# A change to a kernel

A Trainium2 kernel in raw Bass. Each change is traced through the code before it is run; then its result is given, and at the end why.

## The inputs

From the reference program:

~~~python
D_MODEL = 1024
BATCH = 1
SEQ = 512
DEPTH = 1
HEAD_DIM = 64
MIX_WIDTH = D_MODEL
NSA_WIDTH = MIX_WIDTH // 2
DSA_WIDTH = MIX_WIDTH - NSA_WIDTH
NSA_HEADS = NSA_WIDTH // HEAD_DIM
NSA_KV_HEADS = 2
NSA_KV_W = NSA_KV_HEADS * HEAD_DIM
DSA_HEADS = DSA_WIDTH // HEAD_DIM
DSA_KV_HEADS = 2
DSA_KV_W = DSA_KV_HEADS * HEAD_DIM
IDX_HEADS = 4
IDX_DIM = 64
CMP_BLOCK = 32
CMP_STRIDE = 16
CMP_HIDDEN = 256
SEL_BLOCK = 64
SEL_TOPN = 16
WINDOW = 512
DSA_TOPK_MAX = 256
ROPE_THETA = 10000.0
EPS = 1e-6
Q_BLOCK = 128
SEL_Q_BLOCK = 64
NEG = -1e30
FORCE = 1e6
ATTN_SCALE = HEAD_DIM ** -0.5
IN_WIDTHS = (NSA_WIDTH, NSA_KV_W, NSA_KV_W, NSA_KV_W, NSA_KV_W, NSA_KV_W, NSA_KV_W,
             3 * NSA_HEADS, NSA_WIDTH,
             DSA_WIDTH, DSA_KV_W, DSA_KV_W, IDX_HEADS * IDX_DIM, IDX_DIM, IDX_HEADS, DSA_WIDTH)
IN_COLS = sum(IN_WIDTHS)
DEPTH_2 = 2
CTX_LEN = 256
GRID_W = 64
N_MOD = 9
GROUP_W = 256
MIX_W = 4 * GROUP_W
FNET_HEADS = 4
FNET_HD = GROUP_W // FNET_HEADS
def setup_inputs(seed=0):
    out = dict(first_inputs(seed))
    for name, value in second_inputs(seed + 1).items():
        if name != "x":
            out[name + "_2"] = value
    return out
def setup_inputs(seed=0):
    import zlib
    import numpy as np
    out = dict(_drawn_inputs(seed))
    spreads = {}
    factors = {'norm_gain': 8.0,
     'nsa_q_gain': 8.0,
     'nsa_kc_gain': 30.849,
     'nsa_ks_gain': 8.0,
     'nsa_kw_gain': 8.0,
     'cmp_pe_k': 8.0,
     'cmp_k_b1': 29.246,
     'cmp_pe_v': 11.666,
     'cmp_v_b1': 64.0,
     'dsa_q_gain': 8.0,
     'dsa_k_gain': 8.0,
     'ctx_2': 200.0,
     'c_ctx_2': 66.968,
     'g_q_2': 200.0,
     'w_uq_2': 23.048,
     'g_kv_2': 200.0,
     'g_sgu_2': 200.0,
     'b_sgu_2': 200.0,
     's_pool_2': 175.488,
     'g_ffn2_2': 115.296,
     'b_ada_2': 5.333,
     'g_ffn1_2': 8.0,
     'w13_ffn1_2': 5.049,
     'w2_ffn1_2': 5.227,
     'g_mix_2': 19.602,
     'w_fnet_2': 64.0,
     'w_sgu_2': 3.789,
     'w_pool_2': 3.756,
     'w_ukv_2': 8.0}
    for name, (base, spread) in spreads.items():
        noise = np.random.default_rng([zlib.crc32(name.encode()), seed]).standard_normal(out[name].shape)
        drawn = base * np.exp(spread * noise) if base else spread * noise
        out[name] = jnp.asarray(drawn.astype(out[name].dtype))
    for name, factor in factors.items():
        out[name] = (out[name] * factor).astype(out[name].dtype)
    return out
~~~

## The kernel

This version passes the check below. Parts that the changes do not touch are left out, as marked.

~~~python
from contextlib import ExitStack, contextmanager
from itertools import count
import concourse.bass as bass
from concourse import mybir
P = 128
SERIAL = count()
F32 = mybir.dt.float32
F32R = mybir.dt.float32r
ALU = mybir.AluOpType
ACT = mybir.ActivationFunctionType
AX_X = mybir.AxisListType.X
D = 1024
# ... lines 13 to 15 left out
HD = 64
# ... lines 17 to 38 left out
COL_TILES = [("kc", 0), ("vc", 0), ("qi", 0), ("qi", 2), ("ki", 0), ("ks", 0), ("kw", 0), ("k_d", 0)]
# ... lines 40 to 145 left out
def start(c, dram):
    nc = c.nc
    c.hT = c.sb("hT", [P, KT, TOK])
    c.ident = c.sb("ident", [P, P])
# ... lines 150 to 154 left out
    c.PS = c.ctx.enter_context(nc.psum_tensor("PS", [P, 8, 512], F32))
# ... lines 156 to 159 left out
    with nc.Block() as block:
        @block.sync
        def _(sp):
            sp.dma_start(c.ident[:], dram["identity"]).then_inc(const_in.sem, 16)
# ... lines 164 to 169 left out
class Operand:
# ... lines 171 to 178 left out
    def first_use(self):
        first, self.made = not self.made, True
        return first
# ... lines 182 to 304 left out
def project_rows(c, ring, x, w, col0, n_cols, tiles, out, after=None, beside=None, share=None):
# ... lines 306 to 316 left out
    def bank(s, j):
# ... lines 318 to 320 left out
    with nc.Block() as block:
# ... lines 322 to 352 left out
        def _(dve):
            ch = c.dve.on(dve)
            def evac(i):
# ... lines 356 to 358 left out
                for j in range(len(ts)):
                    last = nc.vector.tensor_copy(out[:, t0 + j, a:a + m], bank(s, j)[:, 0:m])
# ... lines 361 to 384 left out
        def _(pe):
            def products_of(i, k, js):
# ... lines 387 to 389 left out
                for j in js:
                    tok = slice(ts[j] * P, (ts[j] + 1) * P)
                    for xt, wt, start in ((hi, whi, k == 0), (hi, wlo, False), (lo, whi, False)):
                        last = nc.tensor.matmul(bank(s, j)[:, 0:m], xt[:, k, tok], wt[:, k, 0:m], start=start,
# ... lines 394 to 424 left out
def load_first(c, ring, x, dram, after):
# ... lines 426 to 429 left out
    with scope(nc) as sb:
# ... lines 431 to 433 left out
        with nc.Block() as block:
# ... lines 435 to 460 left out
            def _(pe):
                for n in range(2 * QT):
                    t, half = n // 2, n % 2
                    pe.wait_ge(scaled, t + 1)
                    for j in range(4):
                        k = 4 * half + j
                        last = nc.tensor.transpose(c.PS[:, n % 8, j * P:(j + 1) * P], rows[:, t, k * P:(k + 1) * P], c.ident[:])
# ... lines 468 to 491 left out
def project_first(c, sb, ring, x, T, Q, KK, KL, Vx, rows, dram):
# ... lines 493 to 524 left out
    with nc.Block() as block:
# ... lines 526 to 651 left out
        def _(pe):
            def products_of(i, k):
                s = s0 + i
                for j in range(2):
                    whi, wlo = (t[:, s % 2, :].rearrange("p (j k n) -> p j k n", j=2, k=KT)[:, j, k, :] for t in (ring.hi, ring.lo))
                    for wt, xt, first, end in ((whi, hi, k == 0, False), (whi, lo, False, False), (wlo, hi, False, k == KT - 1)):
                        last = nc.tensor.matmul(col_bank(s, j), wt, xt[:, k, :], start=first, stop=end)
                return last
            def rows_of(i, t):
# ... lines 661 to 664 left out
                for k in range(KT):
                    for xt, wt, first, end in ((hi, whi, k == 0, False), (hi, wlo, False, False), (lo, whi, False, k == KT - 1)):
                        last = nc.tensor.matmul(row_bank(s, t)[:, 0:m], xt[:, k, tok], wt[:, k, 0:m], start=first, stop=end)
# ... lines 668 to 690 left out
def compress(c, T, KKc, KLc, Vc, dram, share):
# ... lines 692 to 698 left out
    with scope(nc) as sb:
# ... lines 700 to 706 left out
        S = room[:, 0:4 * SEQ].rearrange("p (i g n) -> p i g n", i=2, g=GROUPS)
# ... lines 708 to 713 left out
        with nc.Block() as block:
# ... lines 715 to 735 left out
            def _(pe):
# ... lines 737 to 755 left out
                for g in range(GROUPS):
                    last = nc.tensor.transpose(c.PS[:, 6, g * CMP_PAD:(g + 1) * CMP_PAD], R2[:, g].rearrange("p a d -> p (a d)"), c.ident[0:CMP_PAD, 0:CMP_PAD])
# ... lines 758 to 872 left out
def attend_first(c, sb, rows, O, Q, KK, KL, KKc, KLc, Vx, Vc, scores, sc_at, tri, dram, share):
# ... lines 874 to 890 left out
    gates = sb("gates", [P, QT, 3 * HEADS])
    co, tmp = sb("co", [P, 2, HEADS]), sb("o_tmp", [P, 2, HEADS, HD])
    top = sb("top", [P, 8])
    first, row_first = [0], [0]
    for u in units:
        first.append(first[-1] + GROUPS * u.tiles)
        row_first.append(row_first[-1] + u.row_items)
    items = [(i, g, kt) for i, u in enumerate(units) for g in range(GROUPS) for kt in range(u.tiles)]
    rows_of = [[("row", i, j) for j in range(u.row_items)] for i, u in enumerate(units)] + 3 * [[]]
    order = rows_of[0] + rows_of[1] + [("max", 0, 0)] + rows_of[2] + [("max", 1, 0)]
    for i in range(n_units - 2):
        order += [("max", i + 2, 0)] + rows_of[i + 3]
    place = {x: n for n, x in enumerate(order)}
    def bank(kind, i, j=0):
        return place[kind, i, j] % 2
    def wait_bank(pe, kind, i, j=0):
        n = place[kind, i, j]
        if n < 2:
            return
        what, ip, jp = order[n - 2]
        if what == "row":
            pe.wait_ge(maxed, row_first[ip] + jp + 1)
        else:
            pe.wait_ge(moved, ip + 1)
    def o_bank(i, g):
        return 4 + 2 * (i % 2) + g
    with nc.Block() as block:
        @block.sync
        def _(sp):
            sp.dma_start(negeye[:], dram["neg_eye"]).then_inc(tabs, 16)
            sp.dma_start(cneg[:], dram["cmp_neg"]).then_inc(tabs, 16)
            for i in range(n_units):
                share.load(sp, i)
            ring = Ring(c)
            ring.load_ahead(sp, c.step, cols_step(ring, dram["w_out"], ALL_TILES))
        @block.tensor
        def _(pe):
            def row(i, j):
                u = units[i]
                tok = slice(u.t * P, (u.t + 1) * P)
                wait_bank(pe, "row", i, j)
                b = bank("row", i, j)
                if u.branch == "cmp":
                    for h in range(HEADS):
                        last = nc.tensor.matmul(c.PS[:, b, h * CMP_PAD:(h + 1) * CMP_PAD], Q[:, u.head0 + h, tok], KKc[:, h // PER_GROUP, :],
                                                start=True, stop=True)
                else:
                    last = nc.tensor.matmul(c.PS[:, b, 0:u.keys], Q[:, u.head0 + j, tok], KK[:, u.kv + j // PER_GROUP, 0:u.keys],
                                            start=True, stop=True)
                last.then_inc(rowed, 1)
            def turn(i):
                wait_bank(pe, "max", i)
                pe.wait_ge(maxed, row_first[i + 1])
                for g in range(GROUPS):
                    last = nc.tensor.transpose(c.PS[0:68, bank("max", i), g * P:(g + 1) * P], Mx[:, i % 3, g, :], c.ident[:])
                last.then_inc(turned, 1)
            def score(n):
                i, g, kt = items[n]
                u = units[i]
                tok = slice(u.t * P, (u.t + 1) * P)
                heads = slice(u.head0 + PER_GROUP * g, u.head0 + PER_GROUP * (g + 1))
                keys = slice(0, CMP_PAD) if u.branch == "cmp" else slice(kt * P, (kt + 1) * P)
                k_hi, k_lo = (KKc[:, g, keys], KLc[0:68, g, keys]) if u.branch == "cmp" else (KK[:, u.kv + g, keys], KL[0:68, u.kv + g, keys])
                out = c.PS[0:CMP_PAD if u.branch == "cmp" else P, 2 + n % 2, :]
                if n >= 2:
                    pe.wait_ge(expd, n - 1)
                if g == 0 and kt == 0:
                    pe.wait_ge(copied, i + 1)
                    pe.wait_ge(spread, i + 1)
                    pe.wait_ge(rounded, 1)
                mask = None
                if u.branch == "cmp":
                    mask = cnegr[:, u.t, :]
                elif u.branch == "dsa" and u.t > 0:
                    if g == 0 and kt == 0:
                        pe.wait_ge(picked, u.t)
                    mask = chosen_mask[:, sc_at[u.t] + kt * P:sc_at[u.t] + (kt + 1) * P]
                elif kt == u.t:
                    mask = trir[:]
                nc.tensor.matmul(out, k_hi, Q[:, heads, tok], start=True, stop=False)
                if mask is not None:
                    nc.tensor.matmul(out, mask, identr[:, None, :].to_broadcast([P, PER_GROUP, P]), start=False, stop=False)
                nc.tensor.matmul(out, k_lo, QR[0:68, i % 3, PER_GROUP * g:PER_GROUP * (g + 1), :], start=False, stop=True).then_inc(scored, 1)
            def weigh(n):
                i, g, kt = items[n]
                u = units[i]
                pe.wait_ge(expd, n + 1)
                if g == 0 and kt == 0 and i >= 2:
                    pe.wait_ge(finished, i - 1)
                for h in range(PER_GROUP):
                    if u.branch == "cmp":
                        e, v = E[0:CMP_PAD, n % 3, h * P:(h + 1) * P], Vc[0:CMP_PAD, g, :]
                    else:
                        e, v = E[:, n % 3, h * P:(h + 1) * P], Vx[:, kt, u.kv + g, :]
# ... lines 985 to 999 stand in the diff
                if i + 3 < n_units:
                    k = units[i + 3].row_items
                    for j in range(m * k // last, (m + 1) * k // last):
                        row(i + 3, j)
            weigh(len(items) - 1)
        @block.scalar
        def _(act):
            def copy_q(i):
                u = units[i]
                tok = slice(u.t * P, (u.t + 1) * P)
                if i >= 3:
                    act.wait_ge(scored, first[i - 2])
                for half in range(2):
                    last = nc.scalar.activation(QR[0:HD, i % 3, half:HEADS:2, :], Q[half * HD:(half + 1) * HD, u.head0 + half:u.head0 + HEADS:2, tok].bitcast(F32),
                                                ACT.Copy)
                last.then_inc(copied, 1)
            def move(i):
                act.wait_ge(turned, i + 1)
                if i >= 2:
                    act.wait_ge(spread, i - 1)
                nc.scalar.activation(Rv[64:68, i % 2, :, :], c.PS[64:68, bank("max", i), 0:GROUPS * P].rearrange("p (g q) -> p g q", g=GROUPS),
                                     ACT.Copy).then_inc(moved, 1)
            def exp(n):
                i, g, kt = items[n]
                u = units[i]
                k = CMP_PAD if u.branch == "cmp" else P
                act.wait_ge(scored, n + 1)
                if n >= 3:
                    act.wait_ge(weighed, n - 2)
                nc.scalar.activation(E[0:k, n % 3, :], c.PS[0:k, 2 + n % 2, :], ACT.Exp, scale=SCALE).then_inc(expd, 1)
            act.wait_ge(tabs, 32)
            nc.scalar.activation(identr[:], c.ident[:], ACT.Copy)
            nc.scalar.activation(trir[:], tri[:, SEQ - P:SEQ], ACT.Copy)
            nc.scalar.activation(cnegr[:], cneg[:], ACT.Copy).then_inc(rounded, 1)
            nc.scalar.activation(gates[:], rows[:, :, ROFF["gate"]:ROFF["gate"] + 3 * HEADS], ACT.Sigmoid).then_inc(gated, 1)
            for t in range(QT):
                z = rows[:, t, ROFF["z_n"]:ROFF["z_n"] + D]
                nc.scalar.activation(z, z, ACT.Silu).then_inc(z_ready, 1)
            for i in range(2):
                copy_q(i)
                move(i)
            for n, (i, g, kt) in enumerate(items):
                exp(n)
                if n == first[i] and i + 2 < n_units:
                    copy_q(i + 2)
                    move(i + 2)
        @block.gpsimd
        def _(pool):
            steps = [0]
            def done(ins):
                ins.then_inc(added, 1)
                steps[0] += 1
            def spread_max(i):
                pool.wait_ge(moved, i + 1)
                pool.wait_ge(tabs, 32)
                if i >= 3:
                    pool.wait_ge(scored, first[i - 2])
                if steps[0]:
                    pool.wait_ge(added, steps[0])
                for g in range(GROUPS):
                    last = nc.gpsimd.tensor_tensor(QR[64:68, i % 3, PER_GROUP * g:PER_GROUP * (g + 1), :],
                                                   Rv[64:68, i % 2, g, None, :].to_broadcast([4, PER_GROUP, P]),
                                                   negeye[64:68, :, None].to_broadcast([4, PER_GROUP, P]), ALU.mult)
                last.then_inc(spread, 1)
                pool.wait_ge(spread, i + 1)
            def add(i):
                u = units[i]
                if u.branch == "cmp":
                    return
                pool.wait_ge(finished, i + 1)
                pool.wait_ge(z_ready, QT)
                at, z_at = (512, ROFF["z_d"]) if u.branch == "dsa" else (0, ROFF["z_n"])
                dst, z = O[:, u.t, at:at + 512], rows[:, u.t, z_at:z_at + 512]
                new = tmp[:, i % 2].rearrange("p h d -> p (h d)")
                if u.branch == "dsa":
                    done(nc.gpsimd.tensor_tensor(dst, new, z, ALU.mult))
                else:
                    done(nc.gpsimd.tensor_tensor(dst, dst, new, ALU.add))
                    pool.wait_ge(added, steps[0])
                if u.branch == "win":
# ... lines 1080 to 1089 left out
        def _(dve):
            ch = c.dve.on(dve)
            def maxes(i):
# ... lines 1093 to 1095 left out
                for j in range(u.row_items):
                    dve.wait_ge(rowed, row_first[i] + j + 1)
                    ps = c.PS[:, bank("row", i, j), 0:u.keys]
                    if u.branch == "cmp":
                        ps = c.PS[:, bank("row", i, j), 0:HEADS * CMP_PAD].rearrange("p (h c) -> p h c", h=HEADS)
# ... lines 1101 to 1119 left out
            def finish(i):
                u = units[i]
                dve.wait_ge(weighed, first[i + 1])
                ps = c.PS[:, o_bank(i, 0):o_bank(i, 0) + 2, 0:4 * 66].rearrange("p g (h d) -> p g h d", h=PER_GROUP)
# ... lines 1124 to 1165 left out
def attend(c, sb, tag, units, s_banks, pt_banks, out_banks, finish, between=None, chosen=None, share=None):
# ... lines 1167 to 1173 left out
    S = sb("at_s_" + tag, [P, 2, most])
# ... lines 1175 to 1178 left out
    first = [0]
    for u in units:
        first.append(first[-1] + len(u.pieces))
# ... lines 1182 to 1185 left out
    with nc.Block() as block:
# ... lines 1187 to 1192 left out
        def _(pe):
# ... lines 1194 to 1201 left out
            def turn(p):
# ... lines 1203 to 1206 left out
                for j in range(n):
                    last = nc.tensor.transpose(c.PS[:, pt_banks[p % NPT], j * P:(j + 1) * P], E[:, i % 3, (a + j) * P:(a + j + 1) * P],
                                               c.ident[:])
                last.then_inc(turned.sem, 1)
            def weigh(p):
# ... lines 1212 to 1217 left out
                bank = out_banks[u.group % n_out]
                width = u.v[a].shape[1]
                for j in range(n):
                    last = nc.tensor.matmul(c.PS[:, bank, u.at:u.at + width], PT[:, p % NPT, j * P:(j + 1) * P], u.v[a + j],
# ... lines 1222 to 1225 left out
            for i in range(len(units)):
                if i + 2 < len(units):
                    score(i + 2)
                for p in range(first[i], first[i + 1]):
# ... lines 1230 to 1235 left out
        def _(act):
            def exp(i):
                u = units[i]
                act.wait_ge(masked.sem, b[masked] + i + 1)
                if i >= 3:
                    act.wait_ge(turned.sem, b[turned] + first[i - 2])
# ... lines 1242 to 1252 left out
            for i in range(len(units)):
                for p in range(first[i], first[i + 1]):
# ... lines 1255 to 1259 left out
        def _(dve):
# ... lines 1261 to 1282 left out
            for i in range(len(units)):
                for p in range(first[i], first[i + 1]):
# ... lines 1285 to 1296 left out
                if i >= 1 and units[i - 1].group != units[i].group:
                    dve.wait_ge(weighed.sem, b[weighed] + first[ends[g] + 1])
# ... lines 1299 to 1308 left out
def project_cols(c, ring, x, w, tiles, spans, drain, after=None, wide=None, refill=None):
# ... lines 1310 to 1324 left out
    with nc.Block() as block:
# ... lines 1326 to 1381 left out
        def _(pe):
            def products_of(i, k):
                s = s0 + i
                pe.wait_ge(ring.split, s + 3)
                for j, (_, width, *_) in enumerate(steps[i]):
                    _, whi, wlo = views(s, j)
                    for wt, xt, first, end in ((whi, hi, k == 0, False), (whi, lo, False, False), (wlo, hi, False, k == KT - 1)):
                        for n, (a, e) in enumerate(spans_of(i, j)):
                            last = nc.tensor.matmul(ps(s, j, n, width), wt[:, k, 0:width], xt[:, k, a:e], start=first, stop=end)
# ... lines 1391 to 1403 left out
def turn_rows(c, tiles, n_tok_tiles, out, ring=None, refill=None):
# ... lines 1405 to 1408 left out
    with nc.Block() as block:
# ... lines 1410 to 1415 left out
        def _(pe):
            for n, (j, a, e) in enumerate(items):
                if n >= 4:
                    pe.wait_ge(split.sem, b[split] + n - 3)
                for t in range(a, e):
                    last = nc.tensor.transpose(c.PS[:, n % 4, (t - a) * P:(t - a + 1) * P], tiles[j](t), c.ident[:])
# ... lines 1422 to 1466 left out
class AdaShare:
    def __init__(self, ada, s, bufs, product, shares, finish, earlier=None):
# ... lines 1469 to 1472 left out
        self.first = ada.at
# ... lines 1474 to 1490 left out
    def vector(self, dve, ch, i):
        ada, nc = self.ada, self.ada.nc
        for n in self.of(i):
            if n == self.first:
# ... lines 1495 to 1497 left out
            if n > self.first:
# ... lines 1499 to 1549 left out
class Refill:
# ... lines 1551 to 1565 left out
    def bank(self, n):
        return self.c.PS[:, 2 * (n % 4) + 1, :]
    def tensor(self, pe, i, s):
        pe.wait_ge(self.loaded[i % 2], 32 * (i // 2 + 1))
        for n, blocks in self.items(i):
            if n >= 4:
                pe.wait_ge(self.moved, n - 3)
            for j, t, at in blocks:
                last = self.c.nc.tensor.transpose(self.bank(n)[:, at * P:(at + 1) * P], self.rows[:, i % 2, t, j * P:(j + 1) * P],
                                                  self.c.ident[:])
            last.then_inc(self.turned, 1)
    def scalar(self, act, i):
        for n, blocks in self.items(i):
            act.wait_ge(self.turned, n + 1)
            q = n % 3
            if q < 2:
                dst, src = self.c.hT[:, 2 * i + q, 0:SEQ], self.bank(n)
            else:
                dst, src = self.c.hT[:, 2 * i:2 * i + 2, SEQ:TOK], self.bank(n).rearrange("p (j n) -> p j n", j=2)
# ... lines 1585 to 1605 left out
class Deferred(Operand):
# ... lines 1607 to 1635 left out
    def root(self, act, bank):
        act.wait_ge(self.summed.sem, self.b[self.summed] + 1)
        for a, e in self.spans:
            last = self.c.nc.scalar.activation(self.inv[:, a:e], self.c.PS[:, bank + a // 512, 0:e - a], ACT.Sqrt, bias=self.c.eps[:])
        last.then_inc(self.rooted.sem, 1)
    def sums(self, pe, bank):
        pe.wait_ge(self.added.sem, self.b[self.added] + KT - 1)
        for a, e in self.spans:
            last = self.c.nc.tensor.matmul(self.c.PS[:, bank + a // 512, 0:e - a], self.c.ones[:], self.inv[:, a:e], start=True, stop=True)
# ... lines 1645 to 1666 left out
def ffn(c, sb, ring, x, w13, w2, gates, spans, tag, after=None, shares=None, finish=()):
# ... lines 1668 to 1706 left out
    with nc.Block() as block:
# ... lines 1708 to 1731 left out
        def _(pe):
            def up_products(i):
                q = (s0 + i) % 2
                pe.wait_ge(ring.split, s0 + i + 3)
                for w in range(2):
                    for k in range(KT):
# ... lines 1738 to 1740 left out
                        for wt, xt, first, end in ((whi, hi, k == 0, False), (whi, lo, False, False), (wlo, hi, False, k == KT - 1)):
                            for m, a, e in pieces:
                                last = nc.tensor.matmul(c.PS[:, 4 * q + 2 * w + m, 0:e - a], wt, xt[:, k, a:e], start=first, stop=end)
# ... lines 1744 to 1748 left out
            for s1, n, f0, nf, is_up in phases():
                if not is_up:
                    pe.wait_ge(h_split.sem, hs0 + f0 + nf - 1)
                with pe.Fori(1 if s1 == s0 else 0, n // 2) as i:
                    for s, half, q, k in two(s1, i):
                        pe.wait_ge(ring.split, s + 3)
                        pe.wait_ge(ring.drained, s + 1)
                        for w in range(2):
                            n_k = KT if is_up else nf
                            for kk in range(n_k):
# ... lines 1759 to 1767 left out
                                for wt, xt, first, end in ((whi, xhi, kk == 0, False), (whi, xlo, False, False),
                                                           (wlo, xhi, False, kk == n_k - 1)):
                                    for m, a, e in cuts:
                                        last = nc.tensor.matmul(c.PS[:, 4 * q + 2 * w + m, 0:e - a], wt, xt[:, a:e],
                                                                start=first, stop=end)
# ... lines 1773 to 1921 left out
class RankNorms:
# ... lines 1923 to 1936 left out
    def roots(self, act):
        act.wait_ge(self.summed.sem, self.b[self.summed] + 2)
        for rows, y, spans, rank, gain, sq, inv, banks in self.jobs:
            for (a, e), bank in zip(spans, banks):
                last = self.c.nc.scalar.activation(inv[:, a:e], self.c.PS[0:rows, bank, 0:e - a], ACT.Sqrt, bias=self.c.eps[0:rows],
                                                   scale=1.0 / rank)
            last.then_inc(self.rooted.sem, 1)
    def tensor(self, pe, i):
        if i > 0:
            return
        for m, (rows, y, spans, rank, gain, sq, inv, banks) in enumerate(self.jobs):
            pe.wait_ge(self.squared.sem, self.b[self.squared] + m + 1)
            for (a, e), bank in zip(spans, banks):
                for j in range(sq.shape[1]):
                    last = self.c.nc.tensor.matmul(self.c.PS[0:rows, bank, 0:e - a], self.c.ones1[0:rows, 0:rows], sq[:, j, a:e],
# ... lines 1952 to 1965 left out
def attention_mixer(c, l, spans, cqT, ckvT, krT, mixf, dram, gt):
    nc = c.nc
    n_out = spans[-1][1]
    with scope(nc) as sb:
# ... lines 1970 to 1985 left out
        with scope(nc) as tmp:
# ... lines 1987 to 1996 left out
            with nc.Block() as block:
# ... lines 1998 to 2002 left out
                def _(pe):
                    loads.wait(pe)
                    for i, (what, h, n, a, e) in enumerate(items):
                        if i >= 6:
                            pe.wait_ge(taken.sem, t0 + i - 5)
                        bank = c.PS[:, i % 6, :]
                        if what in ("q", "qs"):
                            wt = w_uq if what == "q" else w_uqs
                            for j in range(2):
                                last = nc.tensor.matmul(bank[0:QKW, 0:e - a], wt[:, j, h * QKW:(h + 1) * QKW], cqT[:, j, a:e],
                                                        start=(j == 0), stop=(j == 1))
                        elif what == "k":
                            last = nc.tensor.matmul(bank[0:QK_NOPE, 0:e - a], w_ukv[:, h, 0, :], ckvT[:, 0, a:e], start=True, stop=True)
                        else:
                            last = nc.tensor.matmul(bank[:, 0:MH * V_HD], ckvT[:, 0, a:e], w_ukv[:, :, 1, :], start=True, stop=True)
# ... lines 2018 to 2022 left out
                def _(dve):
# ... lines 2024 to 2030 left out
                    for i, (what, h, n, a, e) in enumerate(items):
                        bank = c.PS[:, i % 6, :]
                        dve.wait_ge(made.sem, m0 + i + 1)
                        if what == "q" and n == 0:
                            nc.vector.tensor_tensor(A[:], bank[0:QKW, 0:SEQ], cosT[:], ALU.mult).then_inc(taken.sem, 1)
                            dve.wait_ge(taken.sem, t0 + i + 1)
                        elif what == "qs":
                            nc.vector.tensor_tensor(B[:], bank[0:QKW, 0:SEQ], sinT[:], ALU.mult).then_inc(taken.sem, 1)
                            dve.wait_ge(taken.sem, t0 + i + 1)
                            ch.link(nc.vector.tensor_tensor(qT[:, h, 0:SEQ], A[:], B[:], ALU.add))
                        elif what == "q":
                            nc.vector.tensor_copy(qT[:, h, a:e], bank[0:QKW, 0:e - a]).then_inc(taken.sem, 1)
                        elif what == "k":
                            nc.vector.tensor_copy(kT[0:QK_NOPE, h, a:e], bank[0:QK_NOPE, 0:e - a]).then_inc(taken.sem, 1)
                            nc.vector.tensor_copy(kT[rope, h, a:e], kr[rope, a:e])
                        else:
                            nc.vector.tensor_copy(V[:, n, :], bank[:, 0:MH * V_HD]).then_inc(taken.sem, 1)
# ... lines 2048 to 2130 left out
        self.S = [sb("pool_s%d" % w, [P, 2 if w < 8 else 1, ZL]) for w in (2, 4, 8, 16)]
# ... lines 2132 to 2147 left out
        for i, S in enumerate(self.S):
# ... lines 2149 to 2251 left out
def finish_output(c, dram, out):
# ... lines 2253 to 2257 left out
    with scope(nc) as sb:
# ... lines 2259 to 2262 left out
        with nc.Block() as block:
# ... lines 2264 to 2277 left out
            def _(pe):
# ... lines 2279 to 2282 left out
                for n, (half, t) in enumerate(items):
                    if n >= 4:
                        pe.wait_ge(moved[n % 2].sem, n // 2 - 1)
                    for j in range(4):
                        pe.wait_ge(scaled.sem, 4 * half + j + 1)
                        last = nc.tensor.transpose(c.PS[:, 1 + n % 4, j * P:(j + 1) * P], c.hT[:, 4 * half + j, t * P:(t + 1) * P], c.ident[:])
# ... lines 2289 to 2405 left out
def laid_out(i):
# ... lines 2407 to 2423 left out
    first = [OFF[n] + h * HD + np.arange(P) % (HD if n == "ki" else P) for n, h in COL_TILES]
    first += [OFF[n] + np.arange(m) for n, m in ROW_WIDTHS.items()]
    out = dict(
        x=i["x"][0], norm_gain=repeated(i["norm_gain"][0]), w_in=i["w_in"][0][:, np.concatenate(first)], w_out=i["w_out"][0],
# ... lines 2428 to 2458 left out
~~~

## The check

Each version is built for the chip and then run in the instruction-level simulator with its race detector on. The run must end, and the outputs must be finite and agree with the reference within bounds. A version can fail by a data race, a semaphore race, a deadlock, NaN or inf, wrong values, a read of memory that it has not written, or a refusal by the build. The simulator fills memory that was never written with NaN and refuses most reads of bytes that still belong to an earlier tile.

## Change 1, to the kernel above

~~~diff
--- before.py
+++ after.py
@@ -985,15 +985,19 @@
                     last = nc.tensor.matmul(c.PS[:, o_bank(i, g), h * 66:(h + 1) * 66], e, v, start=(kt == 0 and h == 0),
                                             stop=(kt == u.tiles - 1 and h == PER_GROUP - 1), skip_group_check=True)
                 last.then_inc(weighed, 1)
+            def keep_warm(bank, first=False):
+                nc.tensor.matmul(c.PS[:, bank, 3 * P:4 * P], c.ident[:], c.ident[:], start=first, stop=True, skip_group_check=True)
             for i in range(3):
                 for j in range(units[i].row_items):
                     row(i, j)
+                    keep_warm(4 + j % 4, True)
                 if i >= 1:
                     turn(i - 1)
             for n, (i, g, kt) in enumerate(items):
                 score(n)
                 if n >= 1:
                     weigh(n - 1)
+                keep_warm(o_bank(i, g))
                 m, last = n - first[i], first[i + 1] - first[i]
                 if m == 0 and i + 2 < n_units:
                     turn(i + 2)
~~~

### Trace

1. Hunk 1 (helper): `keep_warm(bank, first)` is one fp32 identity product into `c.PS[:, bank, 384:512]`, with no wait and no increment.
   Hunk 2 (prologue): after each `row(i, j)` for units 0 to 2, `keep_warm(4 + j % 4, True)` touches banks 4 to 7.
   Hunk 3 (main loop): after `score(n)` and `weigh(n - 1)`, `keep_warm(o_bank(i, g))` touches bank 4 + 2*(i%2) + g with start False. Semaphores to check: `finished`, `weighed`.

2. Is the operand set legal? `c.ident` is [128, 128] in SBUF and serves as both stationary and moving operand. The output is 128 fp32 columns, 512 bytes, inside one 2 KiB bank. `c.ident` was loaded in `start`, and this block already reads it for `turn`. The helper's parameter `first` is local to it, so the list `first[...]` used by the loops is not shadowed. Both names are fine.

3. Can it spoil weighted sums? `weigh` writes `h * 66:(h + 1) * 66`, so columns 0 to 263. The helper writes 384 to 511, which is disjoint. A start=True call clears the whole bank's written bits, but those calls come only in the prologue, before the first `weigh`. In the main loop start is False, so no bits of an open group are cleared. `weigh` itself clears with `kt == 0 and h == 0`, which for the helper's writes only changes whether the spare columns add or overwrite. `finish` reads `0:4 * 66`, so the spare columns never reach an output.

4. Do the prologue writes meet a reader? Row products use banks 0 and 1, scores use 2 and 3. `finish(0)` needs `weighed` at `first[1]`, and those weighs follow the prologue on the same TensorE queue, where matmuls start and complete in program order. No printed reader of banks 4 to 7 in this block can run that early. What the DVE part of `share` does is left out.

5. Main loop, first trips. n = 0: `score(0)`, then helper into bank 4. n = 1: `score(1)`, `weigh(0)`, helper into unit 0's bank. No earlier unit owns these banks, so units 0 and 1 have no previous `finish` to meet.

6. Trip n = `first[2]`, i = 2, g = 0. Order on the queue: `score(first[2])`, `weigh(first[2] - 1)`, helper into `o_bank(2, 0)` = 4. Bank 4 also belonged to unit 0, and VectorE's `finish(0)` reads `c.PS[:, o_bank(0, 0):o_bank(0, 0) + 2, 0:4 * 66]`, banks 4 and 5. Which wait puts the helper after that read? The protecting line is `if g == 0 and kt == 0 and i >= 2: pe.wait_ge(finished, i - 1)`, here `finished` >= 1. It sits in `weigh(first[2])`, which is issued only on the next trip. The weigh just executed belongs to unit 1 and has no such wait. The helper thus runs one step ahead of the guard.

7. Does another wait close it? `score(first[i])` waits on `expd`, `copied`, `spread`, `rounded`, perhaps `picked`. `expd` and `copied` come from ScalarE; neither `exp` nor `copy_q` waits on `finished`. `spread` follows `moved`, `turned` and `maxed`. Row products wait on `maxed`, which VectorE increments; the order of `maxes` and `finish` on that queue is left out, as is the order of `spread_max` and `add` on GpSimd. In middle units the row waits might therefore cover `finish(i-2)`.

8. Last unit, i = N-1 (N = `n_units`). The opposing read is `finish(N-3)`. During unit N-2, `i + 2 < n_units` and `i + 3 < n_units` are both false, so no `turn` and no `row` is issued and no `maxed` wait arises. The weighs of unit N-2 waited only for `finished` >= N-3, which covers `finish(N-4)`. The helper at `first[N-1]` needs N-2. Only the unseen placement of `picked` or `spread` could supply it; no printed line does.

9. Do disjoint columns excuse this? No. The Trainium skill's PSUM page says a TensorE write and a VectorE read in the same bank and quadrant collide even at disjoint columns, raising an error rather than stalling. Both accesses span all 128 partitions, so all four quadrants overlap.

10. The g = 1 bank: its first helper follows `weigh` of the unit's first item, which has taken the `finished` wait, so that bank is safe. Own-unit `finish(i)` waits `weighed` >= `first[i + 1]`, whose last increment is issued after the unit's last helper, so that pair is ordered too.

11. Weighing: no added wait or increment, so no new deadlock or semaphore race, and values stay intact by step 3. The fault met first should be the unordered bank access at the first item of a unit i >= 2: TensorE writing `o_bank(i, 0)` against `finish(i - 2)` reading it. The remaining doubt is the left-out queue orders.

Verdict before the run: it fails with a data race (chance of passing: 12 in 100).

### Result

The version failed with a data race.

~~~text
PsumBankConflict: PSUM bank conflict (core 0): DVE READ(PS) and the earlier PE WRITE(PS) both use PSUM bank 4, partitions 0-31, and nothing orders them: the earlier instruction is PE instruction #1337 and engine DVE is only synchronized with PE instructions through #1311.
Prior Instruction I-2548 :  PE Matmult out=[dt.float32@PS_set+2432:[[4096, 128], [1, 128]]] in=[dt.float32@ident_set:[[128, 128], [1, 128]], dt.float32@ident_set:[[128, 128], [1, 128]]] start_tensor_calc=False stop_tensor_calc=True tile_size=(128, 128) tile_position=(0, 0) 
Current Instruction I-3878 : DVE Reciprocal wait:S[af_weighed]>=18 out=[dt.float32@co_54_set:[[16, 128], [1, 8]]] in=[dt.float32@PS_set+2112:[[4096, 128], [512, 2], [66, 4]]]  update:S[dve_step]++1
~~~

## Trying a fix

Step 6: DVE I-3878, the Reciprocal after `weighed` >= 18, reads banks 4 and 5; helper I-2548 (#1337) writes bank 4 at 2432 = 2048 + 384, beyond #1311. The helper belongs after `weigh`'s `finished` wait, yet before its `weighed` increment, which releases the unit's own `finish`.

~~~diff
--- before.py
+++ after.py
@@ -975,7 +975,8 @@
                 i, g, kt = items[n]
                 u = units[i]
-                pe.wait_ge(expd, n + 1)
                 if g == 0 and kt == 0 and i >= 2:
                     pe.wait_ge(finished, i - 1)
+                keep_warm(o_bank(i, g))
+                pe.wait_ge(expd, n + 1)
                 for h in range(PER_GROUP):
                     if u.branch == "cmp":
@@ -998,5 +999,4 @@
                 if n >= 1:
                     weigh(n - 1)
-                keep_warm(o_bank(i, g))
                 m, last = n - first[i], first[i + 1] - first[i]
                 if m == 0 and i + 2 < n_units:
~~~

Each helper now follows the `finished` wait for its bank and precedes the last increment that its own `finish` needs. The two waits only swap; no wait or count is added, so no new deadlock. Per bank, helpers and weighs keep their old order, so written bits and sums are unchanged. The remaining risk is a left-out reader of banks 4 to 7, notably against the prologue calls, which the run seems to have passed. Chance of passing: 91 in 100.

The patched version passed the check.

The patched version passed; it was not run on a chip. The patch cures the fault and keeps one helper per item, now issued after the next item's `score`, where there is one, and any `turn` or `row` products of its own trip, and ahead of the `expd` wait. The forecast's "Each helper now follows the `finished` wait" is false for the prologue calls and for units 0 and 1, since that wait needs `i >= 2`. Its view of banks 4 to 7 guessed at left-out lines.

## Why change 1 failed

The deciding rule is from the PSUM page of the Trainium skill: two engines may not touch one bank and quadrant together, even at disjoint columns. Before the change, from unit 2 on, a unit's first write to its output banks came from its own `weigh`, behind the `finished` wait. The helper at a unit's first item put a write to the first of those banks ahead of that wait. If the accesses coincide on a chip, it raises `PSUM_COLLISION` and the colliding read can return wrong data.

The trace in hindsight. Step 6 decided it: "The helper thus runs one step ahead of the guard". Step 9 supplied the rule that disjoint columns do not help. Step 8's counts hold. Step 7 rested on left-out lines, and asked whether the row waits might cover the read. The result settles that nothing ordered the reported pair. That pair is not step 8's last unit: the read waits `weighed` >= 18, which is `first[3]`, so it is `finish(2)`. Step 4's view of the `share` work in this block also rested on left-out lines; the patched version keeps those prologue calls and passed.

To carry over. When a filler matmul is added to a software-pipelined loop, compare its unit index with that of the weigh just before it, and find the wait that orders it after the bank's previous reader. Unused columns of the same PSUM bank and quadrant give no protection.
